# A change to a kernel

A Trainium2 kernel in Tile for eight cores. Each change is traced through the code before it is run; then its result is given, and at the end why.

## The inputs

From the reference program:

~~~python
D_MODEL = 1024
BATCH = 1
SEQ = 512
DEPTH = 1
PLE_DIM = 256
HEAD_DIM = 64
MOBA_HEADS = 8
MOBA_BLOCK = 256
MOBA_TOPK = 3
MOBA_Q_CHUNK = 32
NSA_HEADS = 8
NSA_KV_GROUPS = 2
NSA_HPG = NSA_HEADS // NSA_KV_GROUPS
NSA_CMP_LEN = 32
NSA_CMP_STRIDE = 16
NSA_CMP_HIDDEN = 2 * HEAD_DIM
NSA_SEL_BLOCK = 64
NSA_SEL_TOPN = 16
NSA_WINDOW = 512
NSA_Q_CHUNK = 64
WIN_Q_BLOCK = 128
REL_BUCKETS = 32
REL_MAX_DIST = 128
N_ATTN_HEADS = MOBA_HEADS + NSA_HEADS
MOBA_WIDTH = MOBA_HEADS * HEAD_DIM
NSA_WIDTH = NSA_HEADS * HEAD_DIM
NSA_KV_WIDTH = NSA_KV_GROUPS * HEAD_DIM
NSA_GATE_COLS = 3 * NSA_HEADS
MERGE_COLS = 2 * D_MODEL
IN_SIZES = (MOBA_WIDTH, MOBA_WIDTH, MOBA_WIDTH, NSA_WIDTH) + (NSA_KV_WIDTH,) * 6 + (NSA_GATE_COLS, MERGE_COLS)
IN_COLS = 3 * MOBA_WIDTH + NSA_WIDTH + 6 * NSA_KV_WIDTH + NSA_GATE_COLS + MERGE_COLS
D_FF = 128 * (-(-8 * D_MODEL // (3 * 128)))
CONV_W = 3
RMS_EPS = 1e-6
SCALE = HEAD_DIM ** -0.5
kernel_name = 'hybrid_moba_nsa_convffn_ple'
~~~

The reference program's inputs, by name, type and shape, before any split over the cores:

~~~text
x: bfloat16 [1, 512, 1024]
p: bfloat16 [1, 1, 512, 256]
rel_bias: bfloat16 [16, 32]
attn_norm: bfloat16 [1, 1024]
w_in: bfloat16 [1, 1024, 4888]
moba_q_gain: bfloat16 [1, 64]
moba_k_gain: bfloat16 [1, 64]
nsa_q_gain: bfloat16 [1, 64]
nsa_k_gain: bfloat16 [1, 3, 64]
cmp_pos_k: bfloat16 [1, 32, 64]
cmp_w1_k: bfloat16 [1, 2048, 128]
cmp_w2_k: bfloat16 [1, 128, 64]
cmp_pos_v: bfloat16 [1, 32, 64]
cmp_w1_v: bfloat16 [1, 2048, 128]
cmp_w2_v: bfloat16 [1, 128, 64]
w_br_moba: bfloat16 [1, 512, 1024]
w_br_nsa: bfloat16 [1, 512, 1024]
w_o: bfloat16 [1, 1024, 1024]
ffn_norm: bfloat16 [1, 1024]
w_up: bfloat16 [1, 1024, 5632]
conv_w: bfloat16 [1, 3, 5632]
conv_b: bfloat16 [1, 5632]
w_down: bfloat16 [1, 2816, 1024]
w_ple_gate: bfloat16 [1, 1024, 1024]
w_ple: bfloat16 [1, 256, 1024]
~~~

## The kernel

This version passes the check below. Parts that the changes do not touch are left out, as marked.

~~~python
import math
import ml_dtypes
import numpy as np
import concourse.bass as bass
from concourse import mybir
RG = [list(range(8))]
BF = mybir.dt.bfloat16
F16 = mybir.dt.float16
F32 = mybir.dt.float32
AF = mybir.ActivationFunctionType
ALU = mybir.AluOpType
AX = mybir.AxisListType
# ... lines 13 to 25 left out
def _onehot():
    d = np.arange(113)
    b = _bucket(d)
    oh = np.zeros((32, 113), np.float32)
    oh[b, d] -= 1.0
    oh[31, :] += 1.0
    return np.concatenate([oh[:, ::-1], oh], 1)
def kernel(tc, ins, outs):
    nc = tc.nc
    mm = nc.tensor.matmul
    tr = nc.tensor.transpose
    act = nc.scalar.activation
    ET = mybir.EngineType
    ident_np = np.eye(128, dtype=np.float32)
    blk = np.zeros((128, 128), np.float32)
    blk[:64, :64] = 1.0
    blk[64:, 64:] = 1.0
    c16 = nc.inline_tensor(np.concatenate([ident_np, blk, ident_np[::-1]], 1).astype(np.float16), name="c16")
    oh_d = nc.inline_tensor(_onehot().astype(ml_dtypes.bfloat16), name="oh_d")
    i24 = nc.inline_tensor(np.eye(24, dtype=np.float32).astype(np.float16), name="i24")
    NB = 1376
    with (
        tc.sbuf_pool(name="const", bufs=1) as C,
        tc.sbuf_pool(name="work", bufs=2) as W,
        tc.sbuf_pool(name="att", bufs=3) as A,
        tc.psum_pool(name="ps", bufs=1) as PS,
        tc.tile_pool(name="dram", bufs=1, space=bass.MemoryType.DRAM) as D,
        nc.allow_low_precision(reason="fp16/bf16 operands with fp32 accumulation"),
# ... lines 54 to 60 stand in the diff
        k16 = C.tile([128, 384], F16, name="k16")
        nc.scalar.dma_start(out=k16[:], in_=c16[:, :])
        id16 = k16[:, 0:128]
        blk16 = k16[:, 128:256]
        flip = k16[:, 256:384]
        rbT = C.tile([32, 2, 8], BF, name="rbT")
        nc.scalar.dma_start(out=rbT[:], in_=ins["rel_bias"].rearrange("(a h) b -> b a h", a=2))
        nc.scalar.preload_act_table_set("natural_log_exp_and_others")
        x_in = ins["x"][0].rearrange("(t p) d -> p t d", p=128)
        xt = C.tile([128, 4, 1024], BF, name="xt", tag="s1")
        for t in range(4):
            load(out=xt[:, t], in_=x_in[:, t])
        rows = C.tile([8, 128], BF, name="rows")
        nc.gpsimd.dma_start(out=rows[:], in_=ins["attn_norm"][0].rearrange("(k p) -> k p", p=128))
        oh = C.tile([32, 226], BF, name="oh")
        nc.gpsimd.dma_start(out=oh[:], in_=oh_d[:, :])
        rows2 = C.tile([20, 128], BF, name="rows2")
        nc.vector.memset(rows2[:], 0.0)
        nc.gpsimd.dma_start(out=rows2[0:1, 0:64], in_=ins["moba_q_gain"][:, :])
        nc.gpsimd.dma_start(out=rows2[0:1, 64:128], in_=ins["nsa_q_gain"][:, :])
        nc.gpsimd.dma_start(out=rows2[2:3, 0:64], in_=ins["moba_k_gain"][:, :])
        nc.gpsimd.dma_start(out=rows2[1:4, 64:128], in_=ins["nsa_k_gain"][0])
        nc.gpsimd.dma_start(out=rows2[4:12, :], in_=ins["ffn_norm"][0].rearrange("(k p) -> k p", p=128))
# ... lines 84 to 91 stand in the diff
        nc.vector.memset(bsb[:, 1008:NB], 0.0)
        pid = nc.sync.partition_id()
        gid = pid // 4
        qid = pid % 4
        ppid = nc.gpsimd.partition_id()
        apid = nc.scalar.partition_id()
        vq8 = (vpid % 4) * 8
        aq8 = (apid % 4) * 8
        vg4 = (vpid // 4) * 4
        win = ins["w_in"][0]
        winp = win.rearrange("(k p) n -> p k n", p=128)
        wm = C.tile([128, 8, 664], BF, name="wm", tag="s4")
        w1 = C.tile([128, 2, 4, 128], BF, name="w1")
        nc.gpsimd.dma_start(out=wm[:, :, 448:472], in_=winp[:, :, 2816:2840])
        for s_, nm in enumerate(("cmp_pos_k", "cmp_pos_v")):
            nc.gpsimd.dma_start(
                out=rows2[12 + 4 * s_ : 16 + 4 * s_, :],
                in_=ins[nm][0].rearrange("(i a) d -> i (a d)", a=2)[bass.ds((ppid % 4) * 4, 4), :],
            )
        sel = C.tile([24, 3], F16, name="sel")
        nc.gpsimd.dma_start(
            out=sel[:],
            in_=i24[:, :].rearrange("r (j h) -> r j h", j=3)[:, :, bass.ds(ppid, 1)].rearrange("r j o -> r (j o)"),
        )
        w2 = C.tile([128, 2, 64], BF, name="w2")
        nc.gpsimd.dma_start(out=w2[:, 0], in_=ins["cmp_w2_k"][0])
        nc.gpsimd.dma_start(out=w2[:, 1], in_=ins["cmp_w2_v"][0])
        def load_wm(items):
            for dst, off, own in items:
                load(
                    out=wm[:, :, dst : dst + 64],
                    in_=winp[:, :, off : off + 512][:, :, bass.ds((pid if own else gid) * 64, 64)],
                )
        load_wm([(0, 0, 1), (64, 1536, 1), (128, 512, 1), (192, 2304, 0)])
        bdr = D.tile([2, NB], BF, name="bdr")
        rv = C.tile([128, 2, 256], BF, name="rv", tag="m1")
        cbT = C.tile([31, 512], BF, name="cbT")
        strip = C.tile([128, 2, 512], BF, name="strip")
        nc.gpsimd.memset(strip[:, :, 0:256], 0.0)
        vext = C.tile([128, 3, 4, 65], F16, name="vext")
        nc.gpsimd.memset(vext[:, :, :, 64:65], 1.0)
        vce = C.tile([31, 65], F16, name="vce")
        nc.gpsimd.memset(vce[:, 64:65], 1.0)
        wmg = C.tile([128, 8, 256], BF, name="wmg")
        wbr = C.tile([128, 2, 4, 1024], BF, name="wbr")
        wo = C.tile([128, 8, 1024], BF, name="wo")
        wup = C.tile([128, 8, 2, 352], BF, name="wup")
        wdn = C.tile([128, 3, 1024], BF, name="wdn")
        wpl = C.tile([128, 2, 1024], BF, name="wpl")
        wpg = C.tile([128, 8, 1024], BF, name="wpg")
        KD = [128, 128, 96]
        def load_br():
            nc.vector.memset(wbr[0:1, 0, 0, 0:1], 0.0)
            for k in range(0, 4, 2):
                for a, nm in enumerate(("w_br_moba", "w_br_nsa")):
                    load(out=wbr[:, a, k : k + 2], in_=ins[nm][0].rearrange("(k p) n -> p k n", p=128)[:, k : k + 2])
# ... lines 148 to 154 stand in the diff
                    load(out=wup[:, k : k + 4, a, :], in_=up_src[:, k : k + 4, a, bass.ds(pid * 352, 352)])
# ... lines 156 to 163 stand in the diff
        po = C.tile([64, 256], BF, name="po")
        cwr = C.tile([4, 2, 352], BF, name="cwr")
        hT = C.tile([128, 8, 512], F16, name="hT", tag="s2")
        gcol = C.tile([128, 28], F32, name="gcol")
        pos16 = C.tile([128, 8], F16, name="pos16")
        gq = C.tile([128, 1], F32, name="gq")
        xs_, tp_ = {}, {}
        def xstat(t):
            junk = W.tile([128, 1024], BF, name="junk", tag="f1")
            ss = W.tile([128, 1], F32, name="ss")
            act(junk[:], xt[:, t], AF.Square, accum_out=ss[:])
            ln = W.tile([128, 1], F32, name="ln")
            act(ln[:], ss[:], AF.Ln, bias=epst[:], scale=1.0 / 1024)
            rs = W.tile([128, 1], F32, name="rs")
            act(rs[:], ln[:], AF.Exp, scale=-0.5)
            xs_[t] = rs
        def xscale(t):
            xs = W.tile([128, 1024], F16, name="xs")
            nc.vector.tensor_scalar(out=xs[:], in0=xt[:, t], scalar1=xs_[t][:], scalar2=None, op0=ALU.mult)
            xs_[t] = xs
        def xtr(t):
            tp = bank("a", [128, 8, 128], F16)
# ... lines 186 to 218 stand in the diff
                   rhs=hT[:, k, hf * 256 : hf * 256 + 256], start=(k == 0), stop=(k == 7))
        def proj(ps, c0, m):
            for k in range(8):
                mm(ps[0:m], lhsT=wm[:, k, c0 : c0 + m], rhs=hT[:, k, :], start=(k == 0), stop=(k == 7))
        def norm1(ps, lo):
# ... lines 224 to 232 stand in the diff
            return rsv
        def norm3(ps, lo, gain, rsv, name):
            out = C.tile([128, 512], F16, name=name)
            nc.vector.scalar_tensor_tensor(
# ... lines 237 to 258 stand in the diff
        nc.vector.tensor_copy(pos16[:], rps2[:, 12:20])
        nc.vector.tensor_scalar(out=gq[:], in0=gcol[:, 0:1], scalar1=-0.125, scalar2=None, op0=ALU.mult)
# ... lines 261 to 288 stand in the diff
        hsl = C.tile([128, 64], F32, name="hsl")
        hrec = C.tile([128, 8, 64], F32, name="hrec", tag="m2")
        gate = C.tile([128, 3, 4], F32, name="gate")
        yt = C.tile([128, 4, 128], F16, name="yt")
        ynsa = C.tile([128, 4, 64], F32, name="ynsa")
        pcT = C.tile([31, 4, 128], F16, name="pcT")
# ... lines 295 to 304 stand in the diff
                mm(pv[:], lhsT=hT[:, k, t * 128 : (t + 1) * 128], rhs=wm[:, k, 472:664], start=(k == 0), stop=(k == 7))
            nc.vector.tensor_copy(vext[:, :, t, 0:64], pv[:].rearrange("p (a d) -> p a d", a=3))
        def hidden():
            hps = bank("d", [128, 2, 32])
            for s_ in range(2):
                for i in range(4):
                    mm(hps[:, s_, 0:31], lhsT=w1[:, s_, i, :], rhs=K2[:, s_, 2 * i : 2 * i + 481 : 16], start=(i == 0), stop=(i == 3))
                for i in range(4):
                    mm(hps[:, s_, 31:32], lhsT=w1[:, s_, i, :], rhs=pos16[:, s_ * 4 + i : s_ * 4 + i + 1], start=(i == 0), stop=(i == 3))
            nc.vector.tensor_copy(hsl[:], hps[:].rearrange("p a b -> p (a b)"))
            with tc.collective(replica_groups=RG, shared_outs=[hrec[:]], sems=1) as cc:
                (r,) = cc.sems
                inc = cc.remote_dma_broadcast_einops(hrec[:], hsl[:], remote_sem=r, repeat="R p f -> S p R f")
                cc.wait_inc(r, inc, acquire=[hrec[:]])
            load_br()
        def gates2():
            gps = bank("d", [128, 3, 4])
            for t in range(4):
                mm(gps[:, :, t], lhsT=glT[:, t * 128 : (t + 1) * 128], rhs=sel[:], start=True, stop=True)
            st["gps"] = gps
        def gates3():
            ge = C.tile([128, 3, 4], F32, name="ge")
# ... lines 327 to 339 stand in the diff
                (r,) = cc.sems
                inc = cc.remote_dma_broadcast_einops(
                    mgr[:].rearrange("p r a f -> p r (a f)"), mgs[:].rearrange("p r a f -> p r (a f)"),
                    remote_sem=r, rearrange="R p S f -> S p R f",
                )
                cc.wait_inc(r, inc, acquire=[mgr[:]])
        def stage1(u):
# ... lines 347 to 352 stand in the diff
            cm = A.tile([128, 1], F32, name="cm")
            nc.vector.tensor_tensor_reduce(
                out=cs[:, :n], in0=sp[:, :n], in1=strip[:, h, 384 - qt * 128 : 512], scale=1.0, scalar=3e38,
                op0=ALU.add, op1=ALU.min, accum_out=cm[:],
            )
            pe = A.tile([128, 512], F16, name="pe")
            act(pe[:, :n], cs[:, :n], AF.Exp, scale=-1.0, bias=cm[:])
            st[u] = pe
        def stage2(u):
            qt, ai = units[u]
            pt = bank("b", [128, 4, 128], F16)
            for j in range(qt + 1):
                tr(pt[:, j], st[u][:, j * 128 : (j + 1) * 128], id16)
            pts = A.tile([128, 4, 128], F16, name="pts")
            if u % 2:
                nc.vector.tensor_copy(pts[:, : qt + 1], pt[:, : qt + 1])
            else:
                act(pts[:, : qt + 1], pt[:, : qt + 1], AF.Copy)
            st[u] = pts
# ... lines 372 to 378 stand in the diff
            pp_ = po_t[qt]
            den = A.tile([128, 3], F32, name="den")
            nc.vector.reciprocal(den[:], pp_[:, :, 64])
            nc.vector.tensor_tensor(out=den[:, 1:3], in0=den[:, 1:3], in1=gate[:, 1:3, qt], op=ALU.mult)
            act(yt[:, qt, 0:64], pp_[:, 0, 0:64], AF.Copy, scale=den[:, 0:1])
            o1 = A.tile([128, 64], F32, name="o1")
            act(o1[:], pp_[:, 1, 0:64], AF.Copy, scale=den[:, 1:2])
            nc.vector.scalar_tensor_tensor(
                out=ynsa[:, qt], in0=pp_[:, 2, 0:64], scalar=den[:, 2:3], in1=o1[:], op0=ALU.mult, op1=ALU.add
            )
        def cmp1():
            hs = C.tile([128, 64], F32, name="hs")
            nc.vector.tensor_reduce(
                out=hs[:], in_=hrec[:, bass.ds(vg4, 4), :].rearrange("p r f -> p f r"), axis=AX.X, op=ALU.add
            )
            hsv = hs[:].rearrange("p (a b) -> p a b", a=2)
            hx = C.tile([128, 2, 31], F32, name="hx")
            nc.vector.tensor_tensor(out=hx[:], in0=hsv[:, :, 0:31], in1=hsv[:, :, 31:32].to_broadcast([128, 2, 31]), op=ALU.add)
            hz = C.tile([128, 2, 31], F32, name="hz")
            nc.vector.tensor_tensor(out=hz[:], in0=hx[:], in1=hx[:], op=ALU.mult)
            nc.vector.tensor_scalar(out=hz[:], in0=hz[:], scalar1=0.044715, scalar2=1.0, op0=ALU.mult, op1=ALU.add)
            nc.vector.scalar_tensor_tensor(
                out=hz[:], in0=hz[:], scalar=-2.0 * math.sqrt(2.0 / math.pi), in1=hx[:], op0=ALU.mult, op1=ALU.mult
            )
            nc.vector.tensor_scalar(out=hz[:], in0=hz[:], scalar1=80.0, scalar2=None, op0=ALU.min)
            st["hx"], st["hz"] = hx, hz
        def cmp2():
            act(st["hz"][:], st["hz"][:], AF.Exp)
        def cmp3():
            hx, hz = st["hx"], st["hz"]
            nc.vector.tensor_scalar(out=hz[:], in0=hz[:], scalar1=1.0, scalar2=None, op0=ALU.add)
            nc.vector.reciprocal(hz[:], hz[:])
            hid = C.tile([128, 2, 31], F16, name="hid")
            nc.vector.tensor_tensor(out=hid[:], in0=hx[:], in1=hz[:], op=ALU.mult)
            st["hid"] = hid
        def cmp4():
            kps = bank("d", [128, 32])
            mm(kps[64:128, 0:31], lhsT=w2[:, 0], rhs=st["hid"][:, 0], start=True, stop=True)
            vps = bank("d", [31, 64])
            mm(vps[:], lhsT=st["hid"][:, 1], rhs=w2[:, 1], start=True, stop=True)
            csq = C.tile([128, 31], F16, name="csq")
            act(csq[64:128], kps[64:128, 0:31], AF.Square, scale=0.125)
            kcr = C.tile([128, 31], F32, name="kcr")
            nc.vector.tensor_scalar(out=kcr[64:128], in0=kps[64:128, 0:31], scalar1=gcol[64:128, 1:2], scalar2=None, op0=ALU.mult)
            nc.vector.tensor_copy(vce[:, 0:64], vps[:])
            st["csq"], st["kcr"] = csq, kcr
        def cmp5():
            cms = bank("d", [128, 32])
            mm(cms[64:128, 0:31], lhsT=blk16[64:, 64:], rhs=st["csq"][64:128], start=True, stop=True)
            crs = C.tile([128, 31], F32, name="crs")
            act(crs[64:128], cms[64:128, 0:31], AF.Ln, bias=epst[64:128])
            act(crs[64:128], crs[64:128], AF.Exp, scale=-0.5)
            st["crs"] = crs
        def cmp6():
            kcT = C.tile([128, 31], F16, name="kcT")
            nc.vector.tensor_tensor(out=kcT[64:128], in0=st["kcr"][64:128], in1=st["crs"][64:128], op=ALU.mult)
            st["kcT"] = kcT
        def cmp7():
            sc = bank("d", [128, 4, 32])
            for t in range(4):
                mm(sc[:, t, 0:31], lhsT=qT[64:128, t * 128 : (t + 1) * 128], rhs=st["kcT"][64:128, :], start=True, stop=False)
                mm(sc[:, t, 0:31], lhsT=cbT[:, t * 128 : (t + 1) * 128], rhs=flip[0:31, 97:128], start=False, stop=True)
            st["sc"] = sc
        def cmp8():
            sc = st["sc"]
# ... lines 444 to 446 left out
            cce = C.tile([128, 4, 31], F32, name="cce")
            nc.vector.tensor_tensor(out=cce[:], in0=sc[:, :, 0:31], in1=ccm[:].unsqueeze(2).to_broadcast([128, 4, 31]), op=ALU.subtract)
            st["cce"] = cce
        def cmp9():
            pc = C.tile([128, 4, 31], F16, name="pc")
            act(pc[:], st["cce"][:], AF.Exp, scale=-1.0)
            st["pc"] = pc
        def cmp10():
            pcp = bank("d", [31, 4, 128], F16)
            for t in range(4):
                tr(pcp[:, t], st["pc"][:, t], id16)
            nc.vector.tensor_copy(pcT[:], pcp[:])
        def cmp11():
            ocm = bank("d", [128, 4, 65])
            for t in range(4):
                mm(ocm[:, t], lhsT=pcT[:, t], rhs=vce[:], start=True, stop=True)
            denc = C.tile([128, 4], F32, name="denc")
            nc.vector.tensor_scalar(out=denc[:], in0=ocm[:, :, 64], scalar1=0.5, scalar2=None, op0=ALU.max)
            nc.vector.reciprocal(denc[:], denc[:])
            nc.vector.tensor_tensor(out=denc[:], in0=denc[:], in1=gate[:, 0, :], op=ALU.mult)
# ... lines 467 to 485 stand in the diff
        n_u = len(units)
        for i in range(n_u + 3):
            if i < n_u:
                stage1(i)
            if 2 <= i < n_u + 2:
                stage2(i - 2)
            if 3 <= i < n_u + 3:
                stage3(i - 3)
            if i >= 6 and i % 3 == 0:
                stage4(i // 3 - 2)
            for f_ in fill.get(i, ()):
                f_()
        stage4(3)
        nc.vector.tensor_tensor(out=yt[:, :, 64:128], in0=st["oc"][:], in1=ynsa[:], op=ALU.add)
        yT = C.tile([128, 512], F16, name="yT")
        yp = bank("b", [128, 512], F16)
        for t in range(4):
            tr(yp[:, t * 128 : (t + 1) * 128], yt[:, t], id16)
        nc.vector.tensor_copy(yT[:, 0:256], yp[:, 0:256])
        act(yT[:, 256:512], yp[:, 256:512], AF.Copy)
        yR = C.tile([128, 8, 64], F16, name="yR")
        with tc.collective(replica_groups=RG, shared_outs=[yR[:]], sems=1) as cc:
            (r,) = cc.sems
            inc = cc.remote_dma_broadcast_einops(
                yR[:], yT[:].rearrange("p (s f) -> p s f", s=8), remote_sem=r, rearrange="R p S f -> S p R f"
# ... lines 511 to 516 stand in the diff
        nc.gpsimd.dma_start(out=po[:], in_=ins["p"][0, 0])
        nc.gpsimd.dma_start(
            out=cwr[0:3], in_=ins["conv_w"][0].rearrange("j (a c) -> j a c", a=2)[:, :, bass.ds(ppid * 352, 352)]
        )
        nc.gpsimd.dma_start(
            out=cwr[3:4], in_=ins["conv_b"].rearrange("j (a c) -> j a c", a=2)[:, :, bass.ds(ppid * 352, 352)]
        )
        xop = bank("a", [128, 8, 64])
        for k in range(8):
            mm(xop[:, k], lhsT=xo[:, k * 128 : (k + 1) * 128], rhs=id16[0:64, 0:64], start=True, stop=True)
        xT = C.tile([128, 8, 64], F32, name="xT")
        nc.vector.tensor_copy(xT[:], xop[:])
        cwp = bank("b", [128, 6, 4])
        TT = [(0, 0, 128), (1, 0, 128), (0, 128, 128), (1, 128, 128), (0, 256, 96), (1, 256, 96)]
        for i, (a, c0, m) in enumerate(TT):
            mm(cwp[0:m, i], lhsT=cwr[:, a, c0 : c0 + m], rhs=id16[0:4, 0:4], start=True, stop=True)
        cw = C.tile([128, 6, 4], F32, name="cw")
        nc.vector.tensor_copy(cw[:, 0:4], cwp[:, 0:4])
        nc.vector.tensor_copy(cw[0:96, 4:6], cwp[0:96, 4:6])
        ptp = bank("a", [128, 2, 64])
        for k in range(2):
            mm(ptp[:, k], lhsT=po[:, k * 128 : (k + 1) * 128], rhs=id16[0:64, 0:64], start=True, stop=True)
        pT = C.tile([128, 2, 64], BF, name="pT")
        nc.vector.tensor_copy(pT[:], ptp[:])
        ya = C.tile([128, 4, 64], F16, name="ya")
        yb = C.tile([128, 4, 64], F16, name="yb")
# ... lines 543 to 545 left out
        act(yb[0:64], yRv[64:128, :, 0], AF.Copy)
        act(yb[64:128], yRv[64:128, :, 1], AF.Copy)
# ... lines 548 to 550 left out
        for hh in range(2):
            for a, yy in ((0, ya), (1, yb)):
                t_ = bank("ab"[a], [128, 4, 64])
                for n_ in range(4):
                    nn = hh * 4 + n_
                    for j in range(4):
                        mm(t_[:, n_], lhsT=wbr[:, a, j, nn * 128 : (nn + 1) * 128], rhs=yy[:, j], start=(j == 0), stop=(j == 3))
                tb[hh, a] = t_
        mT = C.tile([128, 8, 64], F16, name="mT")
        for hh in range(2):
            gab = []
            for a in range(2):
                g_ = C.tile([128, 4, 64], F32, name="gab%d%d" % (a, hh), tag=("m1", "m2", "m3", "gab")[hh * 2 + a])
                nc.vector.scalar_tensor_tensor(
                    out=g_[:], in0=thg[:, a * 4 + hh * 2 : a * 4 + hh * 2 + 2].rearrange("p r i f -> p (r i) f"),
                    scalar=1.0, in1=tb[hh, a][:], op0=ALU.add, op1=ALU.mult,
                )
                gab.append(g_)
            nc.vector.tensor_tensor(out=mT[:, hh * 4 : hh * 4 + 4], in0=gab[0][:], in1=gab[1][:], op=ALU.add)
        x1 = C.tile([128, 8, 64], F32, name="x1")
        x1q = C.tile([128, 8, 64], F16, name="x1q")
        x1g = C.tile([128, 8, 64], F32, name="x1g", tag="m4")
# ... lines 573 to 579 stand in the diff
                    mm(ops[:, n_], lhsT=wo[:, k, nn * 128 : (nn + 1) * 128], rhs=mT[:, k], start=(k == 0), stop=(k == 7))
            nc.vector.scalar_tensor_tensor(out=x1[:, hs_], in0=ops[:], scalar=0.5, in1=xT[:, hs_], op0=ALU.mult, op1=ALU.add)
# ... lines 582 to 605 stand in the diff
            nc.gpsimd.memset(u_[:, 0:2], 0.0)
        pend = None
        dps = {}
        def down(n_, ks):
            for i in ks:
                mm(dps[n_][:], lhsT=wdn[0 : KD[i], i, n_ * 128 : (n_ + 1) * 128], rhs=gt[0 : KD[i], i], start=(i == 0), stop=(i == 2))
        ups = {}
        def upmm(i, ks):
            a, c0, m = TT[i]
            if i not in ups:
                ups[i] = bank("a", [128, 512])
            for k in ks:
                mm(ups[i][0:m], lhsT=wup[:, k, a, c0 : c0 + m],
                   rhs=h2a[k // 4][:, :, (k % 4) * 64 : (k % 4) * 64 + 64], start=(k == 0), stop=(k == 7))
        for i, (a, c0, m) in enumerate(TT):
            if i == 0:
                upmm(0, range(4))
                upmm(1, range(4))
                upmm(0, range(4, 8))
                upmm(1, range(4, 8))
            elif i >= 2:
                upmm(i, range(8))
            up = ups[i]
            u = ub[i % 2]
            act(u[0:m, 2:514], up[0:m], AF.Copy)
            t0 = W.tile([128, 512], F32, name="t0", tag="f0")
            act(t0[0:m], up[0:m], AF.Identity, scale=cw[0:m, i, 2:3], bias=cw[0:m, i, 3:4])
            if pend is not None:
                pend()
                pend = None
            t1 = W.tile([128, 512], F32, name="t1", tag="f1")
# ... lines 637 to 658 stand in the diff
            i_ = dps[n_][:].rearrange("p (s f) -> p s f", s=8)
            if n_ % 2:
# ... lines 661 to 721 stand in the diff
~~~

## The check

Each version is built for the chip and then run in the instruction-level simulator with its race detector on. The run must end, and the outputs must be finite and agree with the reference within bounds. A version can fail by a data race, a semaphore race, a deadlock, NaN or inf, wrong values, a read of memory that it has not written, or a refusal by the build. The simulator fills memory that was never written with NaN and refuses most reads of bytes that still belong to an earlier tile. Tile gives a tile its slot at its first write; tiles of one tag take their slots in the order in which the code first writes them, while other ready work may be reordered; a deadlock over slots is found when the kernel is built.

## Change 1, to the kernel above

~~~diff
--- before.py
+++ after.py
@@ -54,7 +54,7 @@
         nc.allow_non_contiguous_dma(reason="small strided parameter loads"),
     ):
         def bank(tag, shape, dt=F32):
-            return PS.tile(shape, dt, tag=tag, name="bank_" + tag, bufs=2)
+            return PS.tile(shape, dt, tag=tag, name="bank_" + tag, bufs={"a": 2, "b": 2, "c": 1, "d": 2, "m": 1}[tag])
         sched = tc.manual_schedule(engines={ET.PE, ET.Activation, ET.DVE, ET.SP})
         sched.__enter__()
         load = nc.sync.dma_start
@@ -84,8 +84,9 @@
         vpid = nc.vector.partition_id()
         epst = C.tile([128, 1], F32, name="epst")
         nc.vector.memset(epst[:], EPS)
-        ones16 = C.tile([128, 128], F16, name="ones16")
-        nc.vector.memset(ones16[:], 1.0)
+        ones = C.tile([128, 512], F16, name="ones")
+        nc.vector.memset(ones[:], 1.0)
+        ones16 = ones[:, 0:128]
         bsb = C.tile([2, NB], BF, name="bsb")
         nc.vector.memset(bsb[:, 0:143], 0.0)
         nc.vector.memset(bsb[:, 256:895], BIG)
@@ -148,7 +149,8 @@
             for k in range(0, 8, 2):
                 load(out=wo[:, k : k + 2], in_=ins["w_o"][0].rearrange("(k p) n -> p k n", p=128)[:, k : k + 2])
         def load_ffn():
-            nc.vector.memset(wup[0:1, 0, 0, 0:1], 0.0)
+            nc.vector.memset(wpl[0:1, 0, 0:1], 0.0)
+            load(out=wpl[:], in_=ins["w_ple"][0].rearrange("(k p) n -> p k n", p=128))
             up_src = ins["w_up"][0].rearrange("(k p) (a c) -> p k a c", p=128, a=2)
             for a in range(2):
                 for k in range(0, 8, 4):
@@ -156,8 +158,7 @@
             for i in range(3):
                 load(out=wdn[0 : KD[i], i, :], in_=ins["w_down"][0, bass.ds(pid * 352 + i * 128, KD[i]), :])
         def load_ple():
-            nc.vector.memset(wpl[0:1, 0, 0:1], 0.0)
-            load(out=wpl[:], in_=ins["w_ple"][0].rearrange("(k p) n -> p k n", p=128))
+            nc.vector.memset(wpg[0:1, 0, 0:1], 0.0)
             for k in range(0, 8, 2):
                 load(out=wpg[:, k : k + 2], in_=ins["w_ple_gate"][0].rearrange("(k p) n -> p k n", p=128)[:, k : k + 2])
         xo = C.tile([64, 1024], BF, name="xo")
@@ -186,33 +187,39 @@
             for k in range(8):
                 tr(tp[:, k], xs_[t][:, k * 128 : (k + 1) * 128], id16)
             tp_[t] = tp
-        def xev(t):
+        def xev(t, nd=8):
+            ts_ = slice(t * 128, (t + 1) * 128)
             nc.vector.tensor_tensor(
-                out=hT[:, :, t * 128 : (t + 1) * 128], in0=tp_[t][:],
-                in1=gcol[:, 20:28].unsqueeze(2).to_broadcast([128, 8, 128]), op=ALU.mult,
-            )
+                out=hT[:, 0:nd, ts_], in0=tp_[t][:, 0:nd],
+                in1=gcol[:, 20 : 20 + nd].unsqueeze(2).to_broadcast([128, nd, 128]), op=ALU.mult,
+            )
+            for k in range(nd, 8):
+                act(hT[:, k, ts_], tp_[t][:, k], AF.Copy, scale=gcol[:, 20 + k : 21 + k])
         for t in range(4):
             xstat(t)
         tab = C.tile([32, 2], BF, name="tab")
         nc.vector.tensor_copy(tab[:].unsqueeze(2), rbT[:, :, bass.ds(vpid, 1)])
-        bp = bank("c", [2, 226])
-        mm(bp[:], lhsT=tab[:], rhs=oh[:], start=True, stop=True)
-        nc.vector.tensor_copy(bsb[:, 143:256], bp[:, 0:113])
-        nc.vector.tensor_copy(bsb[:, 895:1008], bp[:, 113:226])
-        load(out=bdr[:], in_=bsb[:])
-        load_wm([(256, 2048, 0), (320, 2560, 0), (384, 2176, 0)])
-        for h in range(2):
-            src = bdr[h : h + 1, 0:256]
-            load(out=rv[:, h], in_=bass.AP(tensor=src.tensor, offset=src.offset, ap=[[1, 128], [1, 256]]))
-        src = bdr[1:2, 384:896]
-        load(out=cbT[:], in_=bass.AP(tensor=src.tensor, offset=src.offset, ap=[[16, 31], [1, 512]]))
-        load_wm([(472, 1024, 1), (536, 2432, 0), (600, 2688, 0)])
-        for s_, nm in enumerate(("cmp_w1_k", "cmp_w1_v")):
-            load(out=w1[:, s_], in_=ins[nm][0].rearrange("(i p) h -> p i h", p=128)[:, bass.ds(qid * 4, 4), :])
-        load(out=wmg[:], in_=winp[:, :, 2840:4888][:, :, bass.ds(pid * 256, 256)])
-        rps = bank("c", [128, 8])
-        mm(rps[:], lhsT=rows[:], rhs=id16[0:8, 0:8], start=True, stop=True)
-        nc.vector.tensor_copy(gcol[:, 20:28], rps[:])
+        def bias_row():
+            bp = bank("m", [2, 226])
+            mm(bp[:], lhsT=tab[:], rhs=oh[:], start=True, stop=True)
+            nc.vector.tensor_copy(bsb[:, 143:256], bp[:, 0:113])
+            nc.vector.tensor_copy(bsb[:, 895:1008], bp[:, 113:226])
+        def load_rest():
+            load(out=bdr[:], in_=bsb[:])
+            load_wm([(256, 2048, 0), (320, 2560, 0), (384, 2176, 0)])
+            for h in range(2):
+                src = bdr[h : h + 1, 0:256]
+                load(out=rv[:, h], in_=bass.AP(tensor=src.tensor, offset=src.offset, ap=[[1, 128], [1, 256]]))
+            src = bdr[1:2, 384:896]
+            load(out=cbT[:], in_=bass.AP(tensor=src.tensor, offset=src.offset, ap=[[16, 31], [1, 512]]))
+            load_wm([(472, 1024, 1), (536, 2432, 0), (600, 2688, 0)])
+            for s_, nm in enumerate(("cmp_w1_k", "cmp_w1_v")):
+                load(out=w1[:, s_], in_=ins[nm][0].rearrange("(i p) h -> p i h", p=128)[:, bass.ds(qid * 4, 4), :])
+            load(out=wmg[:], in_=winp[:, :, 2840:4888][:, :, bass.ds(pid * 256, 256)])
+        wps = bank("d", [128, 512])
+        def warm(n):
+            for _ in range(n):
+                mm(wps[:], lhsT=ones16, rhs=ones[:], start=True, stop=True)
         def projh(ps, c0, m, hf):
             for k in range(8):
                 mm(ps[0:m, hf * 256 : hf * 256 + 256], lhsT=wm[:, k, c0 : c0 + m],
@@ -224,9 +231,11 @@
             sq = W.tile([128, 512], F16, name="sq", tag="h1")
             act(sq[lo:], ps[lo:], AF.Square, scale=0.125)
             return sq
-        def norm2(sq, lo):
-            ms = bank("c", [128, 512])
+        def norm2(sq, lo, tag):
+            ms = bank(tag, [128, 512])
             mm(ms[lo:], lhsT=blk16[lo:, lo:], rhs=sq[lo:], start=True, stop=True)
+            return ms
+        def norm2b(ms, lo):
             rsv = W.tile([128, 512], F32, name="rsv", tag="f0")
             act(rsv[lo:], ms[lo:], AF.Ln, bias=epst[lo:])
             act(rsv[lo:], rsv[lo:], AF.Exp, scale=-0.5)
@@ -237,22 +246,31 @@
                 out=out[lo:], in0=ps[lo:], scalar=gain[lo:], in1=rsv[lo:], op0=ALU.mult, op1=ALU.mult
             )
             return out
+        warm(6)
         xscale(0)
         xtr(0)
+        rps = bank("c", [128, 8])
+        mm(rps[:], lhsT=rows[:], rhs=id16[0:8, 0:8], start=True, stop=True)
+        nc.vector.tensor_copy(gcol[:, 20:28], rps[:])
+        warm(1)
         xscale(1)
         xtr(1)
         xev(0)
+        bias_row()
+        load_rest()
+        warm(1)
         xscale(2)
+        xtr(2)
         xev(1)
-        xtr(2)
+        warm(1)
         xscale(3)
-        xev(2)
         xtr(3)
+        xev(2, 5)
         psA = bank("b", [128, 512])
         psB = bank("b", [128, 512])
         projh(psA, 0, 128, 0)
         projh(psB, 128, 128, 0)
-        xev(3)
+        xev(3, 5)
         rps2 = bank("c", [128, 20])
         mm(rps2[:], lhsT=rows2[:], rhs=id16[0:20, 0:20], start=True, stop=True)
         nc.vector.tensor_copy(gcol[:, 0:20], rps2[:])
@@ -261,28 +279,32 @@
         projh(psA, 0, 128, 1)
         sqA = norm1(psA, 0)
         projh(psB, 128, 128, 1)
-        rsA = norm2(sqA, 0)
         sqB = norm1(psB, 0)
-        qT = norm3(psA, 0, gq, rsA, "qT")
+        msA = norm2(sqA, 0, "c")
+        rsA = norm2b(msA, 0)
         psC = bank("d", [128, 512])
         proj(psC, 256, 128)
-        rsB = norm2(sqB, 0)
+        qT = norm3(psA, 0, gq, rsA, "qT")
+        msB = norm2(sqB, 0, "m")
+        rsB = norm2b(msB, 0)
+        sqC = norm1(psC, 64)
         K2 = C.tile([128, 2, 488], F16, name="K2", tag="m3")
-        sqC = norm1(psC, 64)
-        kT = norm3(psB, 0, gcol[:, 2:3], rsB, "kT")
+        nc.vector.tensor_copy(K2[0:64, 0, :], psC[0:64, bass.ds(vq8, 488)])
+        nc.gpsimd.tensor_copy(K2[64:128, 0, 0:487], K2[0:64, 0, 1:488])
         for h in range(2):
             rvp = bank("a", [128, 256])
             mm(rvp[:], lhsT=flip, rhs=rv[:, h], start=True, stop=True)
             nc.vector.tensor_copy(strip[:, h, 256:512], rvp[:])
+        kT = norm3(psB, 0, gcol[:, 2:3], rsB, "kT")
         psD = bank("d", [128, 512])
         proj(psD, 384, 88)
-        rsC = norm2(sqC, 64)
-        nc.vector.tensor_copy(K2[64:128, 0, 0:487], psC[0:64, bass.ds(vq8 + 1, 487)])
-        act(K2[0:64, 0, 0:487], psC[0:64, bass.ds(aq8, 487)], AF.Copy)
-        wT = norm3(psC, 64, gcol[:, 3:4], rsC, "wT")
+        msC = norm2(sqC, 64, "c")
+        rsC = norm2b(msC, 64)
         def k2_rest():
-            nc.vector.tensor_copy(K2[64:128, 1, 0:487], psD[0:64, bass.ds(vq8 + 1, 487)])
-            act(K2[0:64, 1, 0:487], psD[0:64, bass.ds(aq8, 487)], AF.Copy)
+            nc.vector.tensor_copy(K2[0:64, 1, :], psD[0:64, bass.ds(vq8, 488)])
+            nc.gpsimd.tensor_copy(K2[64:128, 1, 0:487], K2[0:64, 1, 1:488])
+        def w_norm():
+            st["wT"] = norm3(psC, 64, gcol[:, 3:4], rsC, "wT")
         glT = C.tile([24, 512], F16, name="glT")
         def gates1():
             act(glT[:], psD[64:88, :], AF.Copy)
@@ -295,10 +317,11 @@
         mgs = C.tile([128, 8, 2, 64], F16, name="mgs", tag="m4")
         mgr = C.tile([128, 8, 2, 64], F16, name="mgr")
         mg_ps = {}
-        ATT = [(0, kT, 0), (64, kT, 1), (64, wT, 1)]
+        ATT = [(0, kT, 0), (64, kT, 1), (64, None, 1)]
         units = [(qt, ai) for qt in range(4) for ai in range(3)]
         st = {}
         po_t = {}
+        po_all = bank("c", [128, 2, 3, 65])
         def vals(t):
             pv = bank("d", [128, 192])
             for k in range(8):
@@ -327,13 +350,14 @@
             act(ge[:], st["gps"][:], AF.Exp, scale=-1.0)
             nc.vector.tensor_scalar(out=ge[:], in0=ge[:], scalar1=1.0, scalar2=None, op0=ALU.add)
             nc.vector.reciprocal(gate[:], ge[:])
-        def mg_piece(j):
-            i, kq = divmod(j, 2)
-            if kq == 0:
-                mg_ps[i] = bank("d", [128, 512])
-            for k in range(kq * 4, kq * 4 + 4):
-                mm(mg_ps[i][:], lhsT=wmg[:, k, i * 128 : (i + 1) * 128], rhs=hT[:, k, :], start=(k == 0), stop=(k == 7))
-            if kq == 1:
+        def mg_piece(j0, j1):
+            for j in range(j0, j1):
+                mg_one(*divmod(j, 8))
+        def mg_one(i, k):
+            if k == 0:
+                mg_ps[i] = bank("m", [128, 512])
+            mm(mg_ps[i][:], lhsT=wmg[:, k, i * 128 : (i + 1) * 128], rhs=hT[:, k, :], start=(k == 0), stop=(k == 7))
+            if k == 7:
                 act(mgs[:, :, i, :], mg_ps[i][:].rearrange("p (s f) -> p s f", s=8), AF.Copy)
         def mg_send():
             with tc.collective(replica_groups=RG, shared_outs=[mgr[:]], sems=1) as cc:
@@ -347,6 +371,7 @@
             qt, ai = units[u]
             n = (qt + 1) * 128
             b, kt_, h = ATT[ai]
+            kt_ = st["wT"] if kt_ is None else kt_
             sp = bank("a", [128, 512])
             mm(sp[:, :n], lhsT=qT[b : b + 64, qt * 128 : (qt + 1) * 128], rhs=kt_[b : b + 64, 0:n], start=True, stop=True)
             cs = A.tile([128, 512], F32, name="cs")
@@ -372,7 +397,7 @@
         def stage3(u):
             qt, ai = units[u]
             if ai == 0:
-                po_t[qt] = bank("c", [128, 3, 65])
+                po_t[qt] = po_all[:, qt % 2]
             for j in range(qt + 1):
                 mm(po_t[qt][:, ai], lhsT=st[u][:, j], rhs=vext[:, ai, j, :], start=(j == 0), stop=(j == qt))
         def stage4(qt):
@@ -467,19 +492,20 @@
             oc = C.tile([128, 4, 64], F32, name="oc")
             nc.vector.tensor_tensor(out=oc[:], in0=ocm[:, :, 0:64], in1=denc[:].unsqueeze(2).to_broadcast([128, 4, 64]), op=ALU.mult)
             st["oc"] = oc
+        mgp = mg_piece
         fill = {
             0: [k2_rest, lambda: vals(0)],
-            1: [gates1, hidden],
-            2: [lambda: vals(1), gates2],
-            3: [gates3, lambda: vals(2)],
-            4: [lambda: vals(3)],
-            5: [cmp1, lambda: mg_piece(0)],
-            6: [cmp2, cmp3, lambda: mg_piece(1)],
-            7: [cmp4, lambda: mg_piece(2)],
-            8: [cmp5, cmp6, lambda: mg_piece(3), mg_send],
-            9: [cmp7],
-            10: [cmp8],
-            11: [cmp9],
+            1: [w_norm, gates1, hidden],
+            2: [lambda: vals(1)],
+            3: [lambda: mgp(0, 3), gates2],
+            4: [gates3, lambda: vals(2)],
+            5: [cmp1, lambda: mgp(3, 6)],
+            6: [cmp2, lambda: mgp(6, 8)],
+            7: [cmp3, lambda: vals(3)],
+            8: [cmp4, lambda: mgp(8, 11)],
+            9: [cmp5, cmp6, lambda: mgp(11, 14)],
+            10: [cmp7, lambda: mgp(14, 16), mg_send],
+            11: [cmp8, cmp9],
             12: [cmp10],
             13: [cmp11],
         }
@@ -511,6 +537,7 @@
             )
             cc.wait_inc(r, inc, acquire=[yR[:]])
         nc.scalar.preload_act_table_set("gelu_apprx_tanh_and_others")
+        warm(8)
         thg = C.tile([128, 8, 2, 64], F16, name="thg", tag="m5")
         act(thg[:], mgr[:], AF.Tanh, scale=0.5)
         nc.gpsimd.dma_start(out=xo[:], in_=ins["x"][0, bass.ds(ppid * 64, 64), :])
@@ -573,7 +600,7 @@
         s1 = bank("d", [128, 64])
         for hh in range(2):
             hs_ = slice(hh * 4, hh * 4 + 4)
-            ops = bank("c", [128, 4, 64])
+            ops = bank("cm"[hh], [128, 4, 64])
             for n_ in range(4):
                 nn = hh * 4 + n_
                 for k in range(8):
@@ -582,24 +609,30 @@
             act(x1q[:, hs_], x1[:, hs_], AF.Square, scale=1.0 / 32)
             nc.vector.tensor_tensor(out=x1g[:, hs_], in0=x1[:, hs_], in1=gcol[:, 4 + hh * 4 : 8 + hh * 4].unsqueeze(2).to_broadcast([128, 4, 64]), op=ALU.mult)
         for k in range(8):
-            mm(s1[:], lhsT=ones16[:], rhs=x1q[:, k], start=(k == 0), stop=(k == 7))
+            mm(s1[:], lhsT=ones16, rhs=x1q[:, k], start=(k == 0), stop=(k == 7))
         r1 = C.tile([128, 64], F32, name="r1")
         act(r1[:], s1[:], AF.Ln, bias=epst[:])
         act(r1[:], r1[:], AF.Exp, scale=-0.5)
         h2 = C.tile([128, 8, 64], F16, name="h2")
         h2t = C.tile([128, 2, 8, 256], F16, name="h2t", tag="s1")
         h2a = [h2t[:, i] for i in range(2)]
-        for hh in range(2):
-            hs_ = slice(hh * 4, hh * 4 + 4)
-            nc.vector.tensor_tensor(out=h2[:, hs_], in0=x1g[:, hs_], in1=r1[:].unsqueeze(1).to_broadcast([128, 4, 64]), op=ALU.mult)
-            with tc.collective(replica_groups=RG, shared_outs=[h2a[hh]], sems=1) as cc:
-                (r,) = cc.sems
+        with tc.collective(replica_groups=RG, shared_outs=[h2t[:]], sems=2) as cc:
+            for hh in range(2):
+                hs_ = slice(hh * 4, hh * 4 + 4)
+                nc.vector.tensor_tensor(out=h2[:, hs_], in0=x1g[:, hs_], in1=r1[:].unsqueeze(1).to_broadcast([128, 4, 64]), op=ALU.mult)
+                r = cc.sems[hh]
                 inc = cc.remote_dma_broadcast_einops(
                     h2a[hh], h2[:, hs_].rearrange("p k f -> p (k f)"), remote_sem=r, repeat="R p f -> S p R f"
                 )
                 cc.wait_inc(r, inc, acquire=[h2a[hh]])
         nc.scalar.preload_act_table_set("gelu_apprx_tanh_and_others")
-        load_ple()
+        pps = bank("b", [128, 8, 64])
+        for n_ in range(8):
+            for k in range(2):
+                mm(pps[:, n_], lhsT=wpl[:, k, n_ * 128 : (n_ + 1) * 128], rhs=pT[:, k], start=(k == 0), stop=(k == 1))
+        ppT = C.tile([128, 8, 64], F32, name="ppT", tag="m5")
+        nc.vector.tensor_scalar(out=ppT[:], in0=pps[:], scalar1=0.5, scalar2=None, op0=ALU.mult)
+        warm(7)
         gt = C.tile([128, 3, 512], BF, name="gt")
         ub = [C.tile([128, 514], BF, name="ub%d" % i) for i in range(2)]
         for u_ in ub:
@@ -637,22 +670,18 @@
             nc.vector.scalar_tensor_tensor(out=t1[0:m], in0=u[0:m, 1:513], scalar=cw[0:m, i, 1:2], in1=t0[0:m], op0=ALU.mult, op1=ALU.add)
             t2 = W.tile([128, 512], BF, name="t2%d" % a)
             nc.vector.scalar_tensor_tensor(out=t2[0:m], in0=u[0:m, 0:512], scalar=cw[0:m, i, 0:1], in1=t1[0:m], op0=ALU.mult, op1=ALU.add)
+            if i == 0:
+                load_ple()
             if a == 0:
                 acts = W.tile([128, 512], BF, name="acts")
                 def pend(acts=acts, t2=t2, m=m):
                     act(acts[0:m], t2[0:m], AF.Gelu_apprx_tanh)
             else:
                 nc.vector.tensor_tensor(out=gt[0:m, i // 2], in0=acts[0:m], in1=t2[0:m], op=ALU.mult)
-        pps = bank("b", [128, 8, 64])
-        for n_ in range(8):
-            for k in range(2):
-                mm(pps[:, n_], lhsT=wpl[:, k, n_ * 128 : (n_ + 1) * 128], rhs=pT[:, k], start=(k == 0), stop=(k == 1))
-        ppT = C.tile([128, 8, 64], F32, name="ppT", tag="m5")
-        nc.vector.tensor_scalar(out=ppT[:], in0=pps[:], scalar1=0.5, scalar2=None, op0=ALU.mult)
         part = C.tile([128, 2, 8, 4, 64], BF, name="part", tag="s3")
         recv = C.tile([128, 2, 8, 256], BF, name="recv", tag="s2")
-        for n_ in range(5):
-            dps[n_] = bank("bbccd"[n_], [128, 512])
+        for n_ in range(8):
+            dps[n_] = bank("bbddcmaa"[n_], [128, 512])
             down(n_, (0, 1))
         def devac(n_):
             o_ = part[:, n_ // 4, :, n_ % 4, :]
@@ -661,61 +690,55 @@
                 nc.vector.tensor_copy(o_, i_)
             else:
                 act(o_, i_, AF.Copy)
-        def exch(hh):
-            with tc.collective(replica_groups=RG, shared_outs=[recv[:, hh]], sems=1) as cc:
-                (r,) = cc.sems
-                inc = cc.remote_dma_broadcast_einops(
-                    recv[:, hh], part[:, hh].rearrange("p s n f -> p s (n f)"), remote_sem=r, rearrange="R p S f -> S p R f"
-                )
-                cc.wait_inc(r, inc, acquire=[recv[:, hh]])
-        for n_ in range(8):
-            if n_ >= 5:
-                dps[n_] = bank("a", [128, 512])
-                down(n_, (0, 1, 2))
-            else:
+        with tc.collective(replica_groups=RG, shared_outs=[recv[:]], sems=2) as cc:
+            for n_ in range(8):
                 down(n_, (2,))
-            devac(n_)
-            if n_ == 3:
-                exch(0)
-        exch(1)
+                devac(n_)
+                if n_ % 4 == 3:
+                    hh = n_ // 4
+                    inc = cc.remote_dma_broadcast_einops(
+                        recv[:, hh], part[:, hh].rearrange("p s n f -> p s (n f)"), remote_sem=cc.sems[hh],
+                        rearrange="R p S f -> S p R f",
+                    )
+                    cc.wait_inc(cc.sems[hh], inc, acquire=[recv[:, hh]])
+        wps = bank("a", [128, 512])
+        warm(8)
         x2b = C.tile([128, 8, 64], F16, name="x2b")
         x2 = C.tile([128, 8, 64], F32, name="x2", tag="m3")
         sp2 = []
         for hh in range(2):
-            s_ = bank("b", [128, 256])
+            s_ = bank("cm"[hh], [128, 256])
             for rr in range(8):
                 mm(s_[:], lhsT=id16, rhs=recv[:, hh, rr], start=(rr == 0), stop=(rr == 7))
             sv = s_[:].rearrange("p (k f) -> p k f", k=4)
             nc.vector.tensor_tensor(out=x2b[:, hh * 4 : hh * 4 + 4], in0=sv, in1=x1[:, hh * 4 : hh * 4 + 4], op=ALU.add)
             sp2.append(sv)
-        oall = C.tile([64, 2, 8, 512], BF, name="oall", tag="s4")
-        gps_ = []
-        for hh in range(2):
-            gp = bank("c", [128, 4, 64])
-            for n_ in range(4):
-                nn = hh * 4 + n_
-                for k in range(8):
-                    mm(gp[:, n_], lhsT=wpg[:, k, nn * 128 : (nn + 1) * 128], rhs=x2b[:, k], start=(k == 0), stop=(k == 7))
-            gps_.append(gp)
-            if hh == 0:
-                for h3 in range(2):
-                    nc.vector.tensor_tensor(out=x2[:, h3 * 4 : h3 * 4 + 4], in0=sp2[h3], in1=x1[:, h3 * 4 : h3 * 4 + 4], op=ALU.add)
-            hs_ = slice(hh * 4, hh * 4 + 4)
-            th = W.tile([128, 4, 64], F32, name="th")
-            act(th[:], gp[:], AF.Tanh, scale=0.5)
-            nc.vector.scalar_tensor_tensor(out=th[:], in0=th[:], scalar=1.0, in1=ppT[:, hs_], op0=ALU.add, op1=ALU.mult)
-            x3 = W.tile([128, 4, 64], BF, name="x3")
-            nc.vector.tensor_tensor(out=x3[:], in0=th[:], in1=x2[:, hs_], op=ALU.add)
-            xp = bank("a", [64, 512])
-            for k in range(4):
-                mm(xp[:, k * 128 : (k + 1) * 128], lhsT=x3[:, k], rhs=id16, start=True, stop=True)
-            ob = C.tile([64, 512], BF, name="ob%d" % hh)
-            act(ob[:], xp[:], AF.Copy)
-            with tc.collective(replica_groups=RG, shared_outs=[oall[:, hh]], sems=1) as cc:
-                (r,) = cc.sems
-                inc = cc.remote_dma_broadcast_einops(oall[:, hh], ob[:], remote_sem=r, repeat="R p f -> S p R f")
-                cc.wait_inc(r, inc, acquire=[oall[:, hh]])
+        oall = C.tile([64, 4, 8, 256], BF, name="oall", tag="s4")
+        ob = C.tile([64, 4, 256], BF, name="ob")
+        with tc.collective(replica_groups=RG, shared_outs=[oall[:]], sems=4) as cc:
+            for q in range(4):
+                gp = bank("bbdd"[q], [128, 2, 64])
+                for n_ in range(2):
+                    nn = q * 2 + n_
+                    for k in range(8):
+                        mm(gp[:, n_], lhsT=wpg[:, k, nn * 128 : (nn + 1) * 128], rhs=x2b[:, k], start=(k == 0), stop=(k == 7))
+                if q == 0:
+                    for h3 in range(2):
+                        nc.vector.tensor_tensor(out=x2[:, h3 * 4 : h3 * 4 + 4], in0=sp2[h3], in1=x1[:, h3 * 4 : h3 * 4 + 4], op=ALU.add)
+                hs_ = slice(q * 2, q * 2 + 2)
+                th = W.tile([128, 2, 64], F32, name="th")
+                act(th[:], gp[:], AF.Tanh, scale=0.5)
+                nc.vector.scalar_tensor_tensor(out=th[:], in0=th[:], scalar=1.0, in1=ppT[:, hs_], op0=ALU.add, op1=ALU.mult)
+                x3 = W.tile([128, 2, 64], F16, name="x3")
+                nc.vector.tensor_tensor(out=x3[:], in0=th[:], in1=x2[:, hs_], op=ALU.add)
+                xp = bank("a", [64, 256], F16)
+                for k in range(2):
+                    tr(xp[:, k * 128 : (k + 1) * 128], x3[:, k], id16)
+                act(ob[:, q], xp[:], AF.Copy)
+                inc = cc.remote_dma_broadcast_einops(oall[:, q], ob[:, q], remote_sem=cc.sems[q], repeat="R p f -> S p R f")
+                cc.wait_inc(cc.sems[q], inc, acquire=[oall[:, q]])
+        for q in range(4):
             nc.sync.dma_start(
-                out=outs[0][0].rearrange("(r t) n -> t r n", r=8)[:, :, hh * 512 : (hh + 1) * 512], in_=oall[:, hh]
+                out=outs[0][0].rearrange("(r t) n -> t r n", r=8)[:, :, q * 256 : (q + 1) * 256], in_=oall[:, q]
             )
         sched.__exit__(None, None, None)
~~~

### Trace

1. The diff, in order.
- `bank`: bufs become a 2, b 2, c 1, d 2, m 1, which is eight banks.
- `ones` is [128,512] F16, and `ones16` is now a slice of it.
- `load_ffn` and `load_ple`: the `wpl` load moves earlier, the gating memset on `wup` goes, and one on `wpg` comes.
- `xev(t, nd)`: planes nd to 7 go to the scalar engine.
- `bias_row` and `load_rest` wrap old code; the bias bank is now tag m.
- New `wps = bank("d", [128, 512])` and `warm(n)`, called at several places.
- `norm2` is split and takes tags c and m.
- `psC`, `K2` and `psD` are reordered; K2's upper half is now a gpsimd copy; `w_norm` is deferred.
- `po_all` replaces per-tile c banks; `mg_piece` uses m; the fill table changes.
- `ops` uses "cm"; h2, recv and oall become multi-semaphore collectives; `pps` moves up; dps uses "bbddcmaa"; a second `wps = bank("a")`; the tail is in quarters with a transpose.

2. Bank total: 2+2+1+2+1 = 8, and each tile named fits one 2 KiB bank. `po_all` is 2·3·65·4 = 1560 bytes; `pps` is 8·64·4 = 2048; `xp` F16 [64,256] is 512. The capacity closes.

3. `ones[:]` is memset whole before `warm(6)`, so lhsT `ones16` [128,128] and rhs [128,512] are written. The later use `lhsT=ones16` without `[:]` is a slice already.

4. `xev(2, 5)`: the vector engine writes planes 0 to 4, and the loop `range(5, 8)` does 5, 6, 7 with `scale=gcol[:, 20 + k : 21 + k]`, columns 25 to 27. gcol 20:28 is written from `rps`, now after `xtr(0)` and before `xev(0)`. Every plane gets its value.

5. K2: `psC[0:64, bass.ds(vq8, 488)]` with vq8 at most 24 ends at 512, inside the tile. The gpsimd copy reads `K2[0:64, 0, 1:488]`, SBUF only, as the Trainium skill's PSUM page requires of that engine. Column 487 of the upper half stays unwritten; `hidden` reads up to column 2·3+480 = 486. That closes.

6. Tag d is next. In first-write order its tiles are `wps` (in `warm(6)`), `psC` (in `proj(psC, 256, 128)`), `psD` (in `proj(psD, 384, 88)`), then pv, hps and so on. There are two slots: wps takes slot 0, psC takes slot 1. psD needs one of the two released. When does each release?

7. wps: `warm` reads the name `wps` from the enclosing kernel at call time. The calls are `warm(6)`, three `warm(1)` by `xscale(3)`, then `warm(8)` after the yR collective, `warm(7)` after `ppT`, and a last `warm(8)`. The only rebinding printed is `wps = bank("a", [128, 512])`, which stands after `warm(7)`. So the first `warm(8)` and `warm(7)` write the tile first bound to tag d. A tile's release depends on all its accessors, so slot 0 stays held until the `warm(7)` matmuls, far past attention. Lines 444 to 446 sit inside `cmp8` and could not rebind the kernel's name by ordinary assignment.

8. psC: its readers are `norm1(psC, 64)`, the K2 copy, and now `w_norm`, with `st["wT"] = norm3(psC, 64, gcol[:, 3:4], rsC, "wT")`. `w_norm` stands in `fill[1]`. It needs `rsC = norm2b(msC, 64)`, which needs `msC = norm2(sqC, 64, "c")`, a matmul on the tensor engine.

9. Orders by hand. The tensor queue runs: proj psC, msB, the two flip matmuls, proj psD, msC matmul, then stage1(0), vals(0), and so on. `manual_schedule` names PE, Activation, DVE and SP, so these queues appear to keep code order. At proj psD the tensor engine waits for a d slot. Slot 0 waits for `warm(7)`, later on the same queue. Slot 1 waits for `w_norm`, which waits for the msC matmul, also behind proj psD on that queue. Neither can come free: a cycle.

10. Could reordering rescue it? If the msC matmul were moved ahead, rsC could finish. But on the vector queue `k2_rest` (fill 0) stands before `w_norm` (fill 1), and `k2_rest` copies `psD[0:64, bass.ds(vq8, 488)]`. The vector queue would then wait on psD before reaching the reader that frees psC. So both the tensor and the vector order would have to be broken, against a manual schedule of those engines. Slot 0 remains unavailable either way.

11. Would the former code have met this? There d held psC and psD only at this point, in two slots, with no wps; the new long-lived tile is what takes the slot away.

12. Remaining places. Tag c: rps, rps2, msA, msC, po_all, each read before the next first write in the order printed. Tag m: bp, msB, then mg_ps for i = 0 and 1; the evacuation of i = 0 stands before the first matmul of i = 1. `po_all`: `qt % 2` halves share a bank, and each start flag clears that bank's bits, but every group is finished before the next begins on the in-order tensor queue, so data survive. A stage4 read beside a matmul in the other half is a same-bank pair on one tensor, which is serialized.

13. dps "bbddcmaa": a needs ups[4] and ups[5] evacuated, which stand earlier; d is free after `warm(7)`. The second wps in a follows devac(6). The tail transposes F16 x3 into F16 `xp`, as the skill's PSUM page asks for transposes to write the input dtype. The sends of each multi-semaphore collective each use their own semaphore, `cc.sems[hh]` or `cc.sems[q]`. The removed `wup` memset was only a timing gate; wup is filled by its loads.

14. Weighing: the cycle over tag d does not depend on timing, and slot deadlocks are found at build, before any simulated value. No operand seen would be refused first. The forecast is a deadlock: proj psD waits for a slot held by wps until `warm(7)` and by psC until `w_norm`. The remaining doubt is whether the schedule holds a tile in some other way than until its last accessor.

Verdict before the run: it deadlocks (chance of passing: 5 in 100).

### Result

The version deadlocked.

~~~text
concourse.bass_interp.DeadlockException: Deadlock detected!
Tile bank_d_375 (needed by I-376, InstMatmult from kernel.py::229) is waiting for a slot of tag 'd' of pool 'ps' (bufs=2); all of that tag's slots are held by bank_d_214, bank_d_346.
If the tiles on a line above must be live at the same time, raise bufs= for their tag or give some of them another tag.
Core 0, ins I-377, InstMatmult from kernel.py::229 deadlocked waiting for instruction I-376, InstMatmult from kernel.py::229 to start in instruction I-377
Core 0, ins I-378, InstMatmult from kernel.py::229 deadlocked waiting for instruction I-377, InstMatmult from kernel.py::229 to start in instruction I-378
Core 0, ins I-385, InstMatmult from kernel.py::236 deadlocked waiting for instruction I-383, InstMatmult from kernel.py::229 to start in instruction I-385
Core 0, ins I-387, InstActivation from kernel.py::240 deadlocked waiting for instruction I-385, InstMatmult from kernel.py::236 to complete in instruction I-387
Core 0, ins I-388, InstActivation from kernel.py::241 deadlocked waiting for instruction I-387, InstActivation from concourse/kernel
~~~

## Trying a fix

Step 9 of the trace found this cycle. In the message, bank_d_375 is psD, needed by I-376 in proj; bank_d_214 is wps and bank_d_346 is psC. Line 236, which waits behind it, is the msC matmul. The repair is to end the first wps early and free psC before vals(0).

~~~diff
--- before.py
+++ after.py
@@ -495,6 +495,6 @@
         mgp = mg_piece
         fill = {
-            0: [k2_rest, lambda: vals(0)],
-            1: [w_norm, gates1, hidden],
+            0: [k2_rest, w_norm, lambda: vals(0)],
+            1: [gates1, hidden],
             2: [lambda: vals(1)],
             3: [lambda: mgp(0, 3), gates2],
@@ -538,4 +538,5 @@
             cc.wait_inc(r, inc, acquire=[yR[:]])
         nc.scalar.preload_act_table_set("gelu_apprx_tanh_and_others")
+        wps = bank("d", [128, 512])
         warm(8)
         thg = C.tile([128, 8, 2, 64], F16, name="thg", tag="m5")
~~~

psD takes the first wps's slot. Without the fill move, pv of vals(0) would wait for psC or psD, whose last readers stand in fill 1; now w_norm frees psC first. cmp4 has both d slots. The later wps shares d with s1 alone, and both end before dps. Banks stay at eight. The remaining risk is a fault in the new collectives or in left-out lines, which the deadlock would have hidden. Chance of passing: 85 in 100.

The patched version passed the check.

The run confirms that the two edits together clear the deadlock in the check; the patched version was not run on a chip. The patch cures the fault. Neither edit was run alone, so the need for moving `w_norm` rests on reading the code. It gives up a part of the deferral: `w_norm` now stands ahead of `vals(0)` in `fill[0]`, still after `stage1(0)`. No other printed place needs mending.

## Why change 1 failed

The rule is Tile's: a tile takes its slot at its first write and keeps it until its last accessor, and a tag has only its `bufs` slots. Before the change no `wps` existed, and `wT = norm3(psC, 64, gcol[:, 3:4], rsC, "wT")` stood ahead of all fill work. So psD had the second slot at once, and psC could be free for `vals(0)`.

On a chip. The build stops while the instructions are being ordered, so no program exists and nothing reaches a chip.

The trace in hindsight. Steps 7 to 9 decided it: one long-lived `wps` plus psC held by `w_norm` leave no slot for psD, and the msC matmul sits behind psD. These steps hold.

Step 11 is right about the reported wait but stops there. Without `wps`, psC and psD still fill both d slots, and `vals(0)` in `fill[0]` precedes `w_norm` and `gates1` in `fill[1]`, so a second cycle is likely. It was not run, because the patched version closes both at once.

Step 7's remark on the left-out lines in `cmp8` holds, since an ordinary assignment inside a function binds a local name. Step 13's "only a timing gate" fits the passing run, in which the `wup` memset is still absent. Step 14's doubt about how long a tile is held is settled by the message's list of holders.

To carry over. When a tile is bound once and written again by a helper called much later, or its last read is moved into a later fill slot, list every first write of that tag in between and check that for each one a slot is still free, or is released without needing an instruction queued behind the waiter.
